# A change to a kernel

A Trainium2 kernel in Tile. Each change is traced through the code before it is run; then its result is given, and at the end why.

## The inputs

From the reference program:

~~~python
D_MODEL = 1024
BATCH = 1
SEQ = 512
DEPTH = 1
SSD_EXPAND = 2
D_SSD = SSD_EXPAND * D_MODEL
SSD_HEADDIM = 64
SSD_HEADS = D_SSD // SSD_HEADDIM
SSD_GROUPS = 8
SSD_STATE = 128
SSD_CONV = 4
SSD_CHUNK = 128
D_XBC = D_SSD + 2 * SSD_GROUPS * SSD_STATE
POOL_WINDOWS = (2, 4, 8, 16)
POOL_GROUPS = len(POOL_WINDOWS)
D_POOL = D_MODEL
POOL_GDIM = D_POOL // POOL_GROUPS
N_BRANCHES = 2
SPLIT_OFFSETS = (D_SSD, D_SSD + D_XBC, D_SSD + D_XBC + SSD_HEADS, D_SSD + D_XBC + SSD_HEADS + D_POOL)
D_IN_PROJ = D_SSD + D_XBC + SSD_HEADS + D_POOL + N_BRANCHES * D_MODEL
N_EXPERTS = 64
TOP_K = 8
N_EXPERT_GROUPS = 8
EXPERTS_PER_GROUP = N_EXPERTS // N_EXPERT_GROUPS
TOPK_GROUPS = 4
D_EXPERT = 256
D_SHARED = 256
ROUTED_SCALE = 2.5
MOE_BLOCK = 128
N_ADA = 6
EPS = 1e-6
kernel_name = 'hybrid_ssd_pool_moe_block'
~~~

The reference program's inputs, by name, type and shape:

~~~text
x: float32 [1, 512, 1024]
c: float32 [1, 1024]
w_ada: float32 [1, 1024, 6144]
b_ada: float32 [1, 6144]
norm_mix_g: float32 [1, 1024]
w_in: float32 [1, 1024, 9248]
conv_w: float32 [1, 4, 4096]
conv_b: float32 [1, 4096]
dt_bias: float32 [1, 32]
A_log: float32 [1, 32]
D_skip: float32 [1, 32]
ssd_norm_g: float32 [1, 2048]
pool_w: float32 [1, 4, 256, 256]
pool_scale: float32 [1, 1024]
w_br_ssd: float32 [1, 2048, 1024]
w_br_pool: float32 [1, 1024, 1024]
w_out: float32 [1, 1024, 1024]
norm_ffn_g: float32 [1, 1024]
w_router: float32 [1, 1024, 64]
router_bias: float32 [1, 64]
we_gate: float32 [1, 64, 1024, 256]
we_up: float32 [1, 64, 1024, 256]
we_down: float32 [1, 64, 256, 1024]
ws_gate: float32 [1, 1024, 256]
ws_up: float32 [1, 1024, 256]
ws_down: float32 [1, 256, 1024]
final_norm_g: float32 [1024]
~~~

## The kernel

This version passes the check below. Parts that the changes do not touch are left out, as marked.

~~~python
from contextlib import ExitStack
import numpy as np
import concourse.bass as bass
import concourse.bacc as bacc
import concourse.tile as tile
from concourse import mybir
from concourse.bass_utils import run_bass_kernel_spmd
from concourse.masks import make_identity
from concourse._compat import with_exitstack
F32 = mybir.dt.float32
F32R = mybir.dt.float32r
BF16 = mybir.dt.bfloat16
I32 = mybir.dt.int32
AF = mybir.ActivationFunctionType
ALU = mybir.AluOpType
AX = mybir.AxisListType
PSUM = bass.MemoryType.PSUM
DRAM = bass.MemoryType.DRAM
P = 128
T = 512
NT = 4
D = 1024
NK = 8
H = 32
G = 8
E = 64
EPS = 1e-6
OFF_Z, OFF_X, OFF_B, OFF_C, OFF_DT, OFF_XP, OFF_G = 0, 2048, 4096, 5120, 6144, 6176, 7200
WINDOWS = (2, 4, 8, 16)
class Ctx:
    pass
def split(k, raw, h, l):
    nc = k.nc
    nc.scalar.copy(h, raw)
    nc.vector.tensor_sub(l, raw, h.bitcast(F32))
def load_unit(k, pairs, n=2048):
    nc = k.nc
    raw = k.raw.tile([P, 2048], F32, name="raw", tag="raw")[:, :n]
    for view, src in pairs:
        nc.sync.dma_start(view(raw), src)
    h = k.hp.tile([P, 2048], F32R, name="wh", tag="wh")[:, :n]
    l = k.lp.tile([P, 2048], F32R, name="wl", tag="wl")[:, :n]
    split(k, raw, h, l)
    return h, l
def mm3(k, out, sh, sl, mh, ml, first, last):
    nc = k.nc
    nc.tensor.matmul(out, sh, mh, start=first, stop=False)
    nc.tensor.matmul(out, sh, ml, start=False, stop=False)
    nc.tensor.matmul(out, sl, mh, start=False, stop=last)
def rsqrt_mean(k, out, ss, n):
    nc = k.nc
    nc.gpsimd.tensor_scalar(out, ss, 1.0 / n, EPS, op0=ALU.mult, op1=ALU.add)
    nc.gpsimd.tensor_tensor(out, out, k.mhalf[:, :out.shape[1]], op=ALU.pow)
def constants(k):
    nc, cp, a = k.nc, k.c1, k.a
    k.ident = k.const.tile([P, P], F32, name="ident")
    make_identity(nc, k.ident)
    k.ones = cp.tile([P, P], F32, name="ones")
    nc.vector.memset(k.ones, 1.0)
    k.mhalf = k.const.tile([P, NT], F32, name="mhalf")
    nc.vector.memset(k.mhalf, -0.5)
    k.triU = k.const.tile([P, P], F32, name="triU")
    nc.gpsimd.affine_select(k.triU, k.ones, pattern=[[1, P]], compare_op=ALU.is_ge, fill=0.0, base=0, channel_multiplier=-1)
    k.sufL = cp.tile([P, P], F32, name="sufL")
    nc.gpsimd.affine_select(k.sufL, k.ones, pattern=[[-1, P]], compare_op=ALU.is_gt, fill=0.0, base=0, channel_multiplier=1)
    k.sufR = cp.tile([P, P], F32R, name="sufR")
    nc.vector.tensor_copy(k.sufR, k.sufL)
    k.cw = cp.tile([P, 128], F32, name="cw")
    k.cb = cp.tile([P, 32], F32, name="cb")
    rec = cp.tile([P, 16], F32, name="rec")
    nc.gpsimd.iota(rec, pattern=[[1, 16]], base=1, channel_multiplier=0, allow_small_or_imprecise_dtypes=True)
    k.rec = cp.tile([P, 16], F32, name="recip")
    nc.vector.reciprocal(k.rec, rec)
def parameters(k):
    nc, cp, a = k.nc, k.c1, k.a
    k.ng = cp.tile([P, 16], F32, name="ng")
    k.psc = cp.tile([P, 8], F32, name="psc")
    with nc.allow_non_contiguous_dma(reason="small per-channel parameters"):
        nc.sync.dma_start(k.ng.rearrange("p (g j) -> p g j", j=2), a.ssd_norm_g[0].rearrange("(g p j) -> p g j", g=G, j=2))
        nc.sync.dma_start(k.psc.rearrange("p (g j) -> p g j", j=2), a.pool_scale[0].rearrange("(g p j) -> p g j", g=4, j=2))
    def rowb(src, n, name):
        t = cp.tile([P, n], F32, name=name)
        nc.sync.dma_start(t, src.partition_broadcast(P))
        return t
    k.dtb = rowb(a.dt_bias[0], H, "dtb")
    k.negA = rowb(a.A_log[0], H, "negA")
    k.dsk = rowb(a.D_skip[0], H, "dsk")
def ada_acc(k, acc, u):
    nc = k.nc
    w = k.raw.tile([P, 2048], F32, name="raw", tag="raw")
    wv = w.rearrange("p (k f) -> p k f", k=NK)
    nc.sync.dma_start(wv, k.a.w_ada[0].rearrange("(p k) f -> p k f", k=NK)[:, :, u * 256:(u + 1) * 256])
    nc.vector.tensor_scalar(acc, wv[:, 0, :], k.cact[:, 0:1], None, op0=ALU.mult)
    for i in range(1, NK):
        nc.vector.scalar_tensor_tensor(acc, wv[:, i, :], k.cact[:, i:i + 1], acc, op0=ALU.mult, op1=ALU.add)
def ada_row(k, u):
    nc, pool = k.nc, k.wk
    acc = pool.tile([P, 256], F32, name="adacc")
    ada_acc(k, acc, u)
    br = pool.tile([1, 256], F32, name="adab")
    nc.gpsimd.dma_start(br, k.a.b_ada[:, u * 256:(u + 1) * 256])
    ps = k.tr.tile([P, 512], F32, name="tr", tag="tr")
    nc.tensor.matmul(ps[0:1, :256], k.ones[:, 0:1], acc, start=True, stop=True)
    row = pool.tile([1, 256], F32, name="adar")
    nc.vector.tensor_add(row, ps[0:1, :256], br)
    nc.gpsimd.dma_start(k.modrow[:, (u - 8) * 256:(u - 7) * 256], row)
def z_tile(k, t, h, l, zs):
    nc = k.nc
    ps = k.mm.tile([P, 512], F32, name="mm", tag="mm")
    ts_ = slice(t * P, (t + 1) * P)
    for kk in range(NK):
        mm3(k, ps[:, :256], k.uh[:, kk, ts_], k.ul[:, kk, ts_], h[:, kk, :], l[:, kk, :], kk == 0, kk == NK - 1)
    nc.scalar.activation(zs[:, t, :], ps[:, :256], AF.Silu)
def first_unit(k, pool):
# ... lines 115 to 117 left out
    cin = pool.tile([P, NK], F32, name="cin")
    nc.sync.dma_start(cin, a.c[0].rearrange("(p k) -> p k", k=NK))
    xs, chunks = [], []
    def big():
        return pool.tile([P, 2048], F32, name="big", bufs=6)
    for t in range(0, NT, 2):
        pair = big().rearrange("p (t d) -> p t d", t=2)
        for i in range(2):
            nc.sync.dma_start(pair[:, i, :], a.x[0, (t + i) * P:(t + i + 1) * P, :])
            xs.append(pair[:, i, :])
    def chunk(kk):
        if kk < NK:
            w = big().rearrange("p (k s f) -> p k s f", k=NK, s=2)
            for s in range(2):
                nc.sync.dma_start(w[:, :, s, :], adav[:, :, s * D + kk * P:s * D + (kk + 1) * P])
            chunks.append(w)
    chunk(0)
    z0 = pool.tile([P, NK, 288], F32, name="z0")
# ... lines 136 to 138 left out
    x0 = k.raw.tile([P, 2048], F32, name="raw", tag="raw")
# ... lines 140 to 142 left out
    rows = pool.tile([56, P], F32, name="rows")
# ... lines 144 to 146 left out
    k.cact = k.c1.tile([P, NK], F32, name="cact")
    nc.scalar.activation(k.cact, cin, AF.Silu)
    constants(k)
    ss = pool.tile([P, NT], F32, name="pss")
    inv = pool.tile([P, NT], F32, name="pinv")
    xT = pool.tile([P, NK, T], F32, name="xT")
    sq = pool.tile([P, D], F32, name="psq")
    def stat(t):
        if t < NT:
            nc.scalar.activation(sq, xs[t], AF.Square, accum_out=ss[:, t:t + 1])
            rsqrt_mean(k, inv[:, t:t + 1], ss[:, t:t + 1], D)
            nc.vector.tensor_scalar(xs[t], xs[t], inv[:, t:t + 1], None, op0=ALU.mult)
    stat(0)
    for t in range(NT):
        stat(t + 1)
        for hf in range(2):
            ps = k.tr.tile([P, 512], F32, name="tr", tag="tr")
            for q in range(4):
                c = (hf * 4 + q) * P
                nc.tensor.transpose(ps[:, q * P:(q + 1) * P], xs[t][:, c:c + P], k.ident)
            o = xT[:, hf * 4:hf * 4 + 4, t * P:(t + 1) * P]
            pv = ps.rearrange("p (q t) -> p q t", q=4)
            if hf == 0:
                nc.scalar.copy(o, pv)
            else:
# ... lines 172 to 174 left out
    par = pool.tile([P, 56], F32, name="par")
    ps = k.tr.tile([P, 512], F32, name="tr", tag="tr")
# ... lines 177 to 179 left out
    z0h = pool.tile([P, NK, 288], F32R, name="z0h")
    z0l = pool.tile([P, NK, 288], F32R, name="z0l")
    x0h = k.hp.tile([P, 2048], F32R, name="wh", tag="wh").rearrange("p (k f) -> p k f", k=NK)
    x0l = k.lp.tile([P, 2048], F32R, name="wl", tag="wl").rearrange("p (k f) -> p k f", k=NK)
    zps = [(k.mm if t < 3 else k.sd).tile([P, 512], F32, name="zacc", tag="mm" if t < 3 else "sd") for t in range(NT)]
    k.xps = [k.sd.tile([P, 512], F32, name="xacc", tag="sd") for _ in range(2)]
    mods = []
    def ada(kk):
        if kk == NK:
            return
        w = chunks[kk]
        cols = k.tr.tile([P, 512], F32, name="tr", tag="tr")
        half = pool.tile([P, 4, P], F32, name="half", bufs=2)
# ... lines 193 to 197 left out
        prod = pool.tile([P, NK, P], F32, name="prod")
        nc.vector.tensor_mul(prod, w[:, :, 1, :], k.cact[:, :, None].to_broadcast([P, NK, P]))
        acc = pool.tile([P, P], F32, name="pacc", bufs=2)
        nc.vector.tensor_reduce(acc, prod.rearrange("p k f -> p f k"), axis=AX.X, op=ALU.add)
        nc.tensor.matmul(cols[:, 0:1], half[:, 0], k.ones[:, 0:1], start=False, stop=True)
        nc.tensor.matmul(cols[:, 1:2], acc, k.ones[:, 0:1], start=True, stop=True)
        mods.append(cols)
    def modulated(kk):
        mod = pool.tile([P, 2], F32, name="modc", bufs=2)
        nc.vector.tensor_add(mod, mods[kk][:, :2], par[:, kk:kk + 9:8])
        acol = pool.tile([P, 1], F32, name="acol", bufs=2)
        nc.vector.scalar_tensor_tensor(acol, mod[:, 1:2], 1.0, par[:, 16 + kk:17 + kk], op0=ALU.add, op1=ALU.mult)
        uf = pool.tile([P, T], F32, name="uf", bufs=2)
        nc.scalar.activation(uf, xT[:, kk, :], AF.Identity, bias=mod[:, 0:1], scale=acol)
        nc.scalar.copy(k.uh[:, kk, :], uf)
        return uf
    ada(0)
    split(k, z0, z0h, z0l)
    for kk in range(NK):
# ... lines 217 to 221 left out
        if kk == 1:
            cwr = pool.tile([P, P], F32, name="cwr")
# ... lines 224 to 234 left out
    ps = k.tr.tile([P, 512], F32, name="tr", tag="tr")
    nc.tensor.transpose(ps[:, :P], cwr, k.ident)
    nc.vector.tensor_copy(k.cw, ps[:, :P])
    k.zs0 = k.zp.tile([P, NT, 256], F32, name="zs", tag="zs")
# ... lines 239 to 241 left out
def decays(k, pool):
# ... lines 243 to 245 left out
    e = pool.tile([P, n], F32, name="spe")
    nc.vector.scalar_tensor_tensor(e, v, -1.0, v, op0=ALU.mult, op1=ALU.min)
    nc.scalar.activation(e, e, AF.Exp)
    w = pool.tile([P, n], F32, name="spw")
# ... lines 250 to 252 left out
    w2 = pool.tile([P, n], F32, name="spw2")
    nc.vector.tensor_mul(w2, w, w)
    s = pool.tile([P, n], F32, name="sps")
# ... lines 256 to 262 left out
    av = pool.tile([P, NT, H], F32, name="av")
    nc.vector.scalar_tensor_tensor(av, k.dt, -1.0, k.negA[:, None, :].to_broadcast([P, NT, H]), op0=ALU.mult, op1=ALU.mult)
    avr = pool.tile([P, NT, H], F32R, name="avr")
# ... lines 266 to 268 left out
    ps = k.tr.tile([P, 512], F32, name="tr", tag="tr")
    af = av.rearrange("p t h -> p (t h)")
    for i, (m, o) in enumerate(((k.triU, k.ecs), (k.sufL, k.dec), (k.ones, k.cdec))):
        nc.tensor.matmul(ps[:, i * n:(i + 1) * n], m, af, start=True, stop=True)
        nc.scalar.activation(o.rearrange("p t h -> p (t h)"), ps[:, i * n:(i + 1) * n], AF.Exp)
def conv_block(k, ps, blk, out):
    nc = k.nc
    cv = k.wk.tile([P, T], F32, name="cv", bufs=2)
    nc.scalar.activation(cv, ps, AF.Identity, bias=k.cb[:, blk:blk + 1], scale=k.cw[:, 96 + blk:97 + blk])
    for sft in (1, 2, 3):
        j = 3 - sft
        nc.vector.scalar_tensor_tensor(cv[:, sft:], ps[:, :T - sft], k.cw[:, j * 32 + blk:j * 32 + blk + 1], cv[:, sft:],
                                       op0=ALU.mult, op1=ALU.add)
    nc.scalar.activation(out, cv, AF.Silu)
def project_T(k, wh, wl, sl):
    ps = k.mm.tile([P, 512], F32, name="mm", tag="mm")
    for kk in range(NK):
        mm3(k, ps, wh[:, kk, sl], wl[:, kk, sl], k.uh[:, kk, :], k.ul[:, kk, :], kk == 0, kk == NK - 1)
    return ps
def w_in_unit(k, c0):
    wv = k.a.w_in[0].rearrange("(k p) f -> p k f", p=P)
    v3 = lambda t: t.rearrange("p (k f) -> p k f", k=NK)
    h, l = load_unit(k, [(v3, wv[:, :, c0:c0 + 256])])
    return v3(h), v3(l)
def w_in_unit2(k, c0, c1):
    wv = k.a.w_in[0].rearrange("(k p) f -> p k f", p=P)
    v3 = lambda t: t.rearrange("p (k f) -> p k f", k=NK)
    h, l = load_unit(k, [(lambda t: v3(t)[:, :, 0:128], wv[:, :, c0:c0 + 128]),
                         (lambda t: v3(t)[:, :, 128:256], wv[:, :, c1:c1 + 128])])
    return v3(h), v3(l)
def branch_out(k, wrows, yh, yl, acc, first):
    nc = k.nc
# ... lines 301 to 303 left out
    for db in range(8):
        ps = k.mm.tile([P, 512], F32, name="mm", tag="mm")
# ... lines 306 to 314 left out
def ssd_project(k, g, r):
# ... lines 316 to 319 left out
    r.xsT = wk.tile([P, 2, T], F32, name="xsT", bufs=2)
# ... lines 321 to 324 left out
    r.BT = wk.tile([P, T], F32, name="BT", bufs=2)
    r.CT = wk.tile([P, T], F32, name="CT", bufs=2)
# ... lines 327 to 332 left out
    else:
        zh, zl = w_in_unit(k, OFF_Z + g * 256)
        r.zs = k.zp.tile([P, NT, 256], F32, name="zs", tag="zs")
# ... lines 336 to 339 left out
def ssd_scan(k, g, r):
# ... lines 341 to 343 left out
    xsr = wk.tile([P, NT, 4, 64], F32, name="xsr")
    xdt = wk.tile([P, NT, 4, 64], F32, name="xdt")
    xdec = wk.tile([P, 3, 4, 64], F32, name="xdec")
    for hf in range(2):
        ps = k.tr.tile([P, 512], F32, name="tr", tag="tr")
        for q in range(2):
            t = hf * 2 + q
            for m in range(2):
                nc.tensor.transpose(ps[:, q * 256 + m * P:q * 256 + (m + 1) * P], xsT[:, m, t * P:(t + 1) * P], k.ident)
        pv = ps.rearrange("p (t h d) -> p t h d", t=2, h=4)
        th = slice(hf * 2, hf * 2 + 2)
        nc.vector.tensor_mul(xdt[:, th], pv, k.dt[:, th, h4, None].to_broadcast([P, 2, 4, 64]))
        nc.scalar.copy(xsr[:, th], pv)
# ... lines 357 to 359 left out
    Bt = wk.tile([P, 3, P], F32, name="Bt")
    ps = k.tr.tile([P, 512], F32, name="tr", tag="tr")
# ... lines 362 to 364 left out
    cbm = wk.tile([P, NT, P], F32, name="cbm")
    ps = k.tr.tile([P, 512], F32, name="tr", tag="tr")
# ... lines 367 to 372 left out
    def decay(c):
        mh = wk.tile([P, 4, P], F32R, name="movh", bufs=1)
        ml = wk.tile([P, 4, P], F32R, name="movl", bufs=1)
        nc.vector.tensor_mul(mh, tri, k.ah[:, c, h4, None].to_broadcast([P, 4, P]))
        nc.vector.tensor_mul(ml, tri, k.al[:, c, h4, None].to_broadcast([P, 4, P]))
        ps = k.sd.tile([P, 512], F32, name="sd", tag="sd")
        nc.tensor.matmul(ps, k.sufR, mh.rearrange("p h l -> p (h l)"), start=True, stop=False)
        nc.tensor.matmul(ps, k.sufR, ml.rearrange("p h l -> p (h l)"), start=False, stop=True)
        Lt = wk.tile([P, 4, P], F32, name="Lt", bufs=2)
        nc.scalar.activation(Lt.rearrange("p h l -> p (h l)"), ps, AF.Exp)
        nc.vector.tensor_mul(Lt, Lt, cbm[:, c, None, :].to_broadcast([P, 4, P]))
        Lts.append(Lt)
    prev = [None] * NT
    def state(c):
        st = k.sd.tile([P, 512], F32, name="sd", tag="sd")
        nc.tensor.matmul(st[:, :256], Bt[:, c, :], xdec[:, c].rearrange("p h d -> p (h d)"), start=True, stop=True)
        pr = wk.tile([P, 4, 64], F32, name="prev", bufs=2)
        sv = st[:, :256].rearrange("p (h d) -> p h d", h=4)
        if c == 0:
            nc.vector.tensor_copy(pr, sv)
        else:
            nc.vector.tensor_mul(pr, prev[c], k.cdec[:, c, h4, None].to_broadcast([P, 4, 64]))
            nc.vector.tensor_add(pr, pr, sv)
        prev[c + 1] = pr
    y = wk.tile([P, NT, 4, 64], F32, name="y")
    ss = wk.tile([P, NT], F32, name="yss", bufs=2)
    inv = wk.tile([P, NT], F32, name="yinv", bufs=2)
    def out(c):
        Lt = Lts[c]
        yd = k.sd.tile([P, 512], F32, name="sd", tag="sd")
# ... lines 403 to 408 left out
        if c > 0:
            yo = wk.tile([P, 4, 64], F32, name="yo", bufs=2)
# ... lines 411 to 414 left out
        sq = wk.tile([P, 256], F32, name="ysq", tag="xpad")
# ... lines 416 to 438 left out
    r.yh = wk.tile([P, 2, T], F32R, name="yTh")
    r.yl = wk.tile([P, 2, T], F32R, name="yTl")
    yv = y.rearrange("p c h (d j) -> p c j (h d)", j=2)
    for j in range(2):
        ps = k.tr.tile([P, 512], F32, name="tr", tag="tr")
# ... lines 444 to 448 left out
def pool_group(k, gi):
# ... lines 450 to 452 left out
    ph = wk.tile([P, 2, T], F32R, name="plh")
    pl = wk.tile([P, 2, T], F32R, name="pll")
    for m in range(2):
        ps = project_T(k, xh, xl, slice(m * P, (m + 1) * P))
        xp = wk.tile([P, 16 + T], F32, name="xpad")
        nc.gpsimd.memset(xp[:, :16], 0.0)
        nc.scalar.copy(xp[:, 16:], ps)
        s = wk.tile([P, 16 + T], F32, name="pls", tag="cv", bufs=2)
        s2 = wk.tile([P, 16 + T], F32, name="pls2", tag="cv", bufs=2)
# ... lines 462 to 475 left out
    yh = wk.tile([P, 2, T], F32R, name="pTh")
    yl = wk.tile([P, 2, T], F32R, name="pTl")
    yield
    for j in range(2):
        ps = k.mm.tile([P, 512], F32, name="mm", tag="mm")
# ... lines 481 to 487 left out
def weave(dense, thin, ratio):
    dense, n = iter(dense), 0
    for _ in dense:
        n += 1
        if n >= ratio:
            n -= ratio
            next(thin, None)
    for _ in thin:
        pass
# ... lines 497 to 499 left out
    def dense(g):
        if g + 1 < G:
            yield from ssd_project(k, g + 1, rs[g + 1])
        if g > 0:
            yield from branch_out(k, a.w_br_ssd[0, (g - 1) * 256:g * 256, :], rs[g - 1].yh, rs[g - 1].yl, k.ys, g == 1)
        ada_row(k, 8 + 2 * g)
        ada_row(k, 9 + 2 * g)
        if g % 2 == 1:
            yield from pool_group(k, g // 2)
# ... lines 509 to 514 left out
def merge(k, mg):
    nc = k.nc
    mh = mg.tile([P, NK, T], F32R, name="mh")
    ml = mg.tile([P, NK, T], F32R, name="ml")
    for i in range(4):
# ... lines 520 to 522 left out
        for h, l, y in ((sh, sl, k.ys), (qh, ql, k.yp)):
            g = k.xg[2 * (i % 2) + len(ga)].rearrange("p (m t) -> p m t", m=2)
            for m in range(2):
                nc.scalar.activation(g[:, m, :], project_T(k, h, l, slice(m * P, (m + 1) * P)), AF.Sigmoid)
                nc.vector.tensor_mul(g[:, m, :], g[:, m, :], y[:, 2 * i + m, :])
            ga.append(g)
        for m in range(2):
            nc.vector.tensor_add(ga[0][:, m, :], ga[0][:, m, :], ga[1][:, m, :])
            split(k, ga[0][:, m, :], mh[:, 2 * i + m, :], ml[:, 2 * i + m, :])
    return mh, ml
def mix_out(k, mg, mh, ml):
    nc, a = k.nc, k.a
# ... lines 535 to 537 left out
    acc = [pool.tile([P, 512], F32, name="mix", tag=tag) for pool, tag in banks]
    def product(wh, wl, i, j, t, n):
        ts_, ns = slice(t * P, (t + 1) * P), slice(n * 512, n * 512 + 512)
        mm3(k, acc[2 * t + n], mh[:, 2 * i + j, ts_], ml[:, 2 * i + j, ts_], wh[:, j, ns], wl[:, j, ns],
            i + j == 0, i == 3 and j == 1)
# ... lines 543 to 562 left out
                rsqrt_mean(k, inv, inv, D)
                nc.vector.scalar_tensor_tensor(mx, k.hs[:, t, :], inv, k.a2, op0=ALU.mult, op1=ALU.mult)
                nc.vector.tensor_add(mx, mx, k.sh2)
                nc.sync.dma_start(k.u2d[t * P:(t + 1) * P, :], mx)
                nc.sync.dma_start(k.hsd[t * P:(t + 1) * P, :], k.hs[:, t, :])
def rowb(k, pool, src, name):
    t = pool.tile([P, D], F32, name=name)
    k.nc.gpsimd.dma_start(t, src.partition_broadcast(P))
    return t
def ffn_rows(k, fp, tmp):
    nc, a = k.nc, k.a
    k.g1 = rowb(k, tmp, k.modrow[0, 0:D], "g1")
    k.sh2 = rowb(k, fp, k.modrow[0, D:2 * D], "sh2")
    k.a2 = rowb(k, fp, k.modrow[0, 2 * D:3 * D], "a2")
    gf = k.xg[4]
    nc.gpsimd.dma_start(gf, a.norm_ffn_g[0].partition_broadcast(P))
    nc.vector.scalar_tensor_tensor(k.a2, k.a2, 1.0, gf, op0=ALU.add, op1=ALU.mult)
    k.wr = fp.tile([P, NK, E], F32, name="wr")
    nc.gpsimd.dma_start(k.wr, a.w_router[0].rearrange("(p k) e -> p k e", k=NK))
    k.inv2 = fp.tile([P, NT], F32, name="inv2")
    k.rb = fp.tile([P, E], F32, name="rb")
    nc.gpsimd.dma_start(k.rb, a.router_bias[0].partition_broadcast(P))
def ffn_norm(k, sp):
    nc = k.nc
    lg = k.ix.tile([P, NT, E], F32, name="lg", tag="ix")
    for t in range(NT):
        uf = sp.tile([P, NK, P], F32, name="uf2")
        ts_ = slice(t * P, (t + 1) * P)
        turn(k, k.xg[t], (k.u2h[:, :, ts_], k.u2l[:, :, ts_]), uf)
        for kk in range(NK):
            nc.tensor.matmul(lg[:, t, :], uf[:, kk, :], k.wr[:, kk, :], start=kk == 0, stop=kk == NK - 1)
    return lg
def route(k, rp, lg):
    nc, a, mp = k.nc, k.a, k.keep
    sc = rp.tile([P, NT, E], F32, name="sc")
    nc.scalar.activation(sc, lg, AF.Sigmoid)
    ch = rp.tile([P, NT, E], F32, name="ch")
    nc.vector.tensor_add(ch, sc, k.rb[:, None, :].to_broadcast([P, NT, E]))
    top = rp.tile([P, NT * 8, 8], F32, name="top")
    chg = ch.rearrange("p t (g j) -> p (t g) j", j=8)
    for i in range(NT * 8):
        nc.vector.max(top[:, i, :], chg[:, i, :])
    gs = rp.tile([P, NT, 8], F32, name="gsc")
    nc.vector.tensor_add(gs.rearrange("p t g -> p (t g)"), top[:, :, 0], top[:, :, 1])
    low = rp.tile([P, 8, 8], F32, name="low")
    nc.gpsimd.memset(low, 1.0)
    nc.gpsimd.affine_select(low, low, pattern=[[1, 8], [-1, 8]], compare_op=ALU.is_gt, fill=0.0, base=0, channel_multiplier=0)
    gt = rp.tile([P, NT, 8, 8], F32, name="gt")
    eq = rp.tile([P, NT, 8, 8], F32, name="eq")
    other = gs[:, :, None, :].to_broadcast([P, NT, 8, 8])
    mine = gs[:, :, :, None].to_broadcast([P, NT, 8, 8])
    nc.vector.tensor_tensor(gt, other, mine, op=ALU.is_gt)
    nc.vector.tensor_tensor(eq, other, mine, op=ALU.is_equal)
    nc.vector.tensor_mul(eq, eq, low[:, None, :, :].to_broadcast([P, NT, 8, 8]))
    nc.vector.tensor_add(gt, gt, eq)
    rank = rp.tile([P, NT * 8], F32, name="rank")
    nc.vector.tensor_reduce(rank, gt.rearrange("p t g j -> p (t g) j"), axis=AX.X, op=ALU.add)
    gm = rp.tile([P, NT * 8], F32, name="gm")
    nc.vector.tensor_scalar(gm, rank, 4.0, None, op0=ALU.is_lt)
    pen = rp.tile([P, NT * 8], F32, name="pen")
    nc.vector.tensor_scalar(pen, gm, -1.0, 3.0e38, op0=ALU.add, op1=ALU.mult)
    nc.vector.tensor_mul(chg, chg, gm[:, :, None].to_broadcast([P, NT * 8, 8]))
    nc.vector.tensor_add(chg, chg, pen[:, :, None].to_broadcast([P, NT * 8, 8]))
    rep = rp.tile([P, NT, E], F32, name="rep")
    best = rp.tile([P, NT, 8], F32, name="best")
    for t in range(NT):
        nc.vector.max(best[:, t, :], ch[:, t, :])
        nc.vector.match_replace(rep[:, t, :], best[:, t, :], ch[:, t, :], -3.3e38)
    sel = rp.tile([P, NT, E], F32, name="sel")
    nc.vector.tensor_tensor(sel, rep, ch, op=ALU.is_lt)
    selb = rp.tile([P, NT, E], BF16, name="selb")
    nc.vector.tensor_copy(selb, sel)
    pos = k.ix.tile([P, NT + 1, E], F32, name="pos", tag="ix")
    onesb = rp.tile([P, P], BF16, name="onesb")
    nc.vector.memset(onesb, 1.0)
    befb = rp.tile([P, P], BF16, name="befb")
    nc.vector.tensor_sub(befb, k.triU, k.ident)
    for t in range(NT):
        for q in range(t):
            nc.tensor.matmul(pos[:, t, :], onesb, selb[:, q, :], start=q == 0, stop=False)
        nc.tensor.matmul(pos[:, t, :], befb, selb[:, t, :], start=t == 0, stop=True)
    for q in range(NT):
        nc.tensor.matmul(pos[:, NT, :], onesb, selb[:, q, :], start=q == 0, stop=q == NT - 1)
    k.posm = mp.tile([P, NT, E], F32, name="posm")
    nc.vector.scalar_tensor_tensor(k.posm, pos[:, 0:NT, :], 1.0, sel, op0=ALU.add, op1=ALU.mult)
    nc.vector.tensor_scalar(k.posm, k.posm, -1.0, None, op0=ALU.add)
    cnt = rp.tile([P, E], F32, name="cnt")
    nc.vector.tensor_copy(cnt, pos[:, NT, :])
    k.cnt = mp.tile([P, E], I32, name="counts")
    nc.vector.tensor_copy(k.cnt, cnt)
    cm = rp.tile([P, 1], F32, name="cm")
    nc.vector.tensor_reduce(cm, cnt, axis=AX.X, op=ALU.max)
    k.rare = mp.tile([P, 1], I32, name="rare")
    nc.vector.tensor_scalar(k.rare, cm, 2.0 * P, None, op0=ALU.is_gt)
    w = k.wn = mp.tile([P, NT, E], F32, name="wts")
    nc.vector.tensor_mul(w, sc, sel)
    ws = rp.tile([P, NT], F32, name="wsum")
    nc.vector.tensor_reduce(ws, w, axis=AX.X, op=ALU.add)
    nc.vector.reciprocal(ws, ws)
    nc.vector.tensor_mul(w, w, ws[:, :, None].to_broadcast([P, NT, E]))
    nc.vector.tensor_scalar(w, w, 2.5, None, op0=ALU.mult)
    pc = rp.tile([P, 1], F32, name="pc")
    nc.gpsimd.iota(pc, pattern=[[0, 1]], base=0, channel_multiplier=1, allow_small_or_imprecise_dtypes=True)
    k.V = mp.tile([P, NT, E, 5], BF16, name="V")
    nc.vector.tensor_copy(k.V[:, :, :, 0], pc[:, :, None].to_broadcast([P, NT, E]))
    for t in range(NT):
        nc.gpsimd.memset(k.V[:, t, :, 1], float(128 * t - 4096))
    split_bf16(k, rp, w, [k.V[:, :, :, 2 + i] for i in range(3)])
def split_bf16(k, pool, x, parts):
    nc = k.nc
    rest = pool.tile(list(x.shape), F32, name="rest")
    for i, o in enumerate(parts):
        nc.vector.tensor_copy(o, x)
        if i < 2:
            nc.vector.tensor_sub(rest, x, o)
            x = rest
def slot_onehot(k, pm, nb, eng):
    oh = k.wp.tile([P, NT, nb, P], BF16, name="oh", bufs=2)
    for t in range(NT):
        eng.tensor_scalar(oh[:, t], k.iota[:, :nb, :], pm[:, t:t + 1], None, op0=ALU.is_equal)
    return oh
def slot_rows(k, oh, vv, nb):
    nc, wp = k.nc, k.wp
    ps = k.ix.tile([P, nb, 8], F32, name="ixp", tag="ix")
    for b in range(nb):
        for t in range(NT):
            nc.tensor.matmul(ps[:, b, 0:5], oh[:, t, b, :], vv[:, t, :], start=t == 0, stop=t == NT - 1)
    fx = wp.tile([P, nb, 8], F32, name="fx", bufs=2)
    nc.vector.tensor_copy(fx[:, :, 0:5], ps[:, :, 0:5])
    idx = wp.tile([P, nb], I32, name="idx", bufs=8)
    nc.vector.scalar_tensor_tensor(idx, fx[:, :, 0], 4096.0, fx[:, :, 1], op0=ALU.add, op1=ALU.add)
    wt = wp.tile([P, nb], F32, name="wt", bufs=8)
    nc.vector.tensor_reduce(wt, fx[:, :, 2:5], axis=AX.X, op=ALU.add)
    return idx, wt
def gather(k, idx, b, xg, n=P):
    k.nc.gpsimd.indirect_dma_start(out=xg[:n], out_offset=None, in_=k.u2d, bounds_check=T - 1, oob_is_err=False,
                                   in_offset=bass.IndirectOffsetOnAxis(ap=idx[0][:n, b:b + 1], axis=0))
    return xg
def turn(k, src, x, full=None):
    nc = k.nc
    xv = src.rearrange("p (q k) -> p k q", k=NK)
    for hf in range(2):
        ps = k.xt.tile([P, 512], F32, name="xt", tag="xt")
        for q in range(4):
            nc.tensor.transpose(ps[:, q * P:(q + 1) * P], xv[:, hf * 4 + q, :], k.ident)
        ks = slice(hf * 4, hf * 4 + 4)
        pv = ps.rearrange("p (q t) -> p q t", q=4)
        if full is not None:
            nc.scalar.copy(full[:, ks, :], pv)
        nc.scalar.copy(x[0][:, ks, :], pv)
        nc.vector.tensor_sub(x[1][:, ks, :], pv, x[0][:, ks, :].bitcast(F32))
    return x
def split_pair(hp, lp):
    return (hp.tile([P, 2048], F32R, name="wh", tag="wh"), lp.tile([P, 2048], F32R, name="wl", tag="wl"))
def raw_tile(k):
    k.nu += 1
    return k.raws[(k.nu - 1) % len(k.raws)].tile([P, 2048], F32, name="raw", tag="raw")
class Unit:
    def __init__(self, k):
        self.raw = raw_tile(k)
    def split(self, k, pair):
        self.h, self.l = pair
        split(k, self.raw, *pair)
def load_gu(k, gate, up):
    gv, uv = (w.rearrange("(p k) f -> p k f", k=NK) for w in (gate, up))
    units = []
    for hf in range(2):
        unit = Unit(k)
        rv = unit.raw.rearrange("p (k s f) -> p k s f", k=4, s=2)
        k.nc.sync.dma_start(rv[:, :, 0, :], gv[:, hf * 4:hf * 4 + 4, :])
        k.nc.sync.dma_start(rv[:, :, 1, :], uv[:, hf * 4:hf * 4 + 4, :])
        units.append(unit)
    return units
def load_down(k, down):
    unit = Unit(k)
    k.nc.sync.dma_start(unit.raw.rearrange("p (j d) -> p j d", j=2), down.rearrange("(p j) d -> p j d", j=2))
    return unit
def gate_up_mm(k, x, units, ps=None, halves=(0, 1)):
    xh, xl = x
    if ps is None:
        ps = k.gu.tile([P, 512], F32, name="gu", tag="gu")
    for hf in halves:
        h, l = units[hf].h, units[hf].l
        for q in range(4):
            kk = hf * 4 + q
            sl = slice(q * 512, q * 512 + 512)
            mm3(k, ps, xh[:, kk, :], xl[:, kk, :], h[:, sl], l[:, sl], kk == 0, kk == NK - 1)
    return ps
def gate_act(k, ps):
    nc = k.nc
    hid = k.wp.tile([P, 256], F32, name="hid", bufs=2)
    nc.scalar.activation(hid, ps[:, :256], AF.Silu)
    nc.vector.tensor_mul(hid, hid, ps[:, 256:])
    return hid
def down_in(k, hid, hx):
    nc = k.nc
    hv = hid.rearrange("p (q j) -> p j q", j=2)
    ps = k.ht.tile([P, 2, P], F32, name="ht", tag="ht")
    for j in range(2):
        nc.tensor.transpose(ps[:, j, :], hv[:, j, :], k.ident)
    nc.scalar.copy(hx[0], ps)
    nc.vector.tensor_sub(hx[1], ps, hx[0].bitcast(F32))
    return hx
def down_half(k, hx, unit, n):
    hh, hl = hx
    wh, wl = unit.h, unit.l
    ps = k.yo.tile([P, 512], F32, name="yo", tag="yo")
    for j in range(2):
        sl = slice(j * D + n * 512, j * D + n * 512 + 512)
        mm3(k, ps, hh[:, j, :], hl[:, j, :], wh[:, sl], wl[:, sl], j == 0, j == 1)
    return ps
def down(k, hx, unit, n, y, w=None):
    ps = down_half(k, hx, unit, n)
    o = y[:, n * 512:(n + 1) * 512]
    if w is None:
        k.nc.scalar.copy(o, ps)
    else:
        k.nc.scalar.activation(o, ps, AF.Copy, scale=w)
def scatter(k, idx, b, y, n=P):
    k.nc.gpsimd.indirect_dma_start(out=k.Y, out_offset=bass.IndirectOffsetOnAxis(ap=idx[0][:n, b:b + 1], axis=0), in_=y[:n],
                                   in_offset=None, bounds_check=T - 1, oob_is_err=False, compute_op=ALU.add)
def whole_block(k, xg, idx, b, gu, dn, xT, hx):
    hid = gate_act(k, gate_up_mm(k, turn(k, xg, xT), gu))
    down_in(k, hid, hx)
    for n in range(2):
        down(k, hx, dn, n, k.yl[0], idx[1][:, b:b + 1])
    scatter(k, idx, b, k.yl[0])
def shared_expert(k, sp, gu, dn):
    nc = k.nc
    x = [tuple(u[:, :, t * P:(t + 1) * P] for u in (k.u2h, k.u2l)) for t in range(NT)]
    ps = [(k.gu if t < 2 else k.yo).tile([P, 512], F32, name="gus", tag="gu" if t < 2 else "yo") for t in range(NT)]
    for t in range(NT):
        gate_up_mm(k, x[t], gu, ps[t], (0,))
    dn.split(k, split_pair(k.hp, k.lp))
    hx = [tuple(u[:, 0:2, t * P:(t + 1) * P] for u in (k.u2h, k.u2l)) for t in range(NT)]
    for t in range(NT):
        gate_up_mm(k, x[t], gu, ps[t], (1,))
        if t > 0:
            down_in(k, hid, hx[t - 1])
        hid = gate_act(k, ps[t])
    down_in(k, hid, hx[NT - 1])
    for t in range(NT):
        y = k.yl[t % 2]
        for n in range(2):
            down(k, hx[t], dn, n, y)
        nc.sync.dma_start(k.Y[t * P:(t + 1) * P, :], y)
def experts(k, shared):
    nc, tc, a = k.nc, k.tc, k.a
    ET = mybir.EngineType
    idx, xg, gu, dn, oh, counts = {}, {}, {}, {}, {}, {}
    def load(e):
        if e < E:
            gu[e] = load_gu(k, a.we_gate[0, e], a.we_up[0, e])
            dn[e] = load_down(k, a.we_down[0, e])
        elif e == E:
            k.hs2 = [token_pair(k, k.hsd, t) for t in (0, 2)]
        else:
            k.rows = raw_tile(k).rearrange("p (j d) -> p j d", j=2)
            nc.sync.dma_start(k.rows[:, 0, :], k.modrow[0, 3 * D:4 * D].partition_broadcast(P))
            nc.sync.dma_start(k.rows[:, 1, :], a.final_norm_g.partition_broadcast(P))
    def onehot(e):
        if e < E:
            oh[e] = slot_onehot(k, k.posm[:, :, e], 2, nc.vector if e < 5 else nc.gpsimd)
    def index(e):
        if e < E:
            idx[e] = slot_rows(k, oh.pop(e), k.V[:, :, e, :], 2)
    def count(e, engines=(ET.Pool,)):
        if (e, engines) not in counts:
            counts[e, engines] = nc.values_load(k.cnt[0:1, e:e + 1], min_val=0, max_val=T, engines=engines)
        return counts[e, engines]
    def sized(n, rows, move):
        if len(rows) == 1:
            return move(rows[0])
        mid = len(rows) // 2
        with tc.If(n <= rows[mid - 1]) as some:
            sized(n, rows[:mid], move)
        with some.Else():
            sized(n, rows[mid:], move)
    def first(e, move):
        sized(count(e), (16, 32, 48, 64, 80, 96, 112, P), move)
    def second(e, move):
        n = count(e)
        with tc.If(n > P):
            with tc.If(n <= P + 64) as some:
                move(64)
            with some.Else():
                move(P)
    def fetch(e):
        if e < E:
            xg[e] = k.xg[e % 3]
            first(e, lambda n: gather(k, idx[e], 0, xg[e], n))
    def fetch_over(e):
        if e < E:
            second(e, lambda n: gather(k, idx[e], 1, k.xg[3 + e % 2], n))
    load(0)
    for e in range(4):
        onehot(e)
        index(e)
    for e in range(3):
        xg[e] = gather(k, idx[e], 0, k.xg[e])
    shared()
    onehot(4)
    gu[0][0].split(k, k.gu0w[0])
    gu[0][1].split(k, k.gu1w)
    load(1)
    turn(k, xg[0], k.xT[0])
    with tc.manual_schedule():
        fetch_over(0)
        fetch_over(1)
        for e in range(E):
            more = e + 1 < E
            xT, xnext = k.xT[e % 2], k.xT[(e + 1) % 2]
            hx, hlast = k.hx[e % 2], k.hx[(e + 1) % 2]
            fetch(e + 3)
            def last_down(n):
                if e > 0:
                    down(k, hlast, dn[e - 1], n, k.yl[(e + 1) % 2], idx[e - 1][1][:, 0:1])
            def splits():
                if more:
                    gu[e + 1][0].split(k, k.gu0w[(e + 1) % 2])
                dn[e].split(k, k.dnw[e % 2])
            with tc.If(count(e, (ET.PE, ET.Activation, ET.DVE)) <= P) as big:
                g0 = gate_up_mm(k, xT, gu[e])
                splits()
                hid = gate_act(k, g0)
                if more:
                    turn(k, xg[e + 1], xnext)
                    gu[e + 1][1].split(k, k.gu1w)
                last_down(0)
                last_down(1)
                down_in(k, hid, hx)
            with big.Else():
                turn(k, k.xg[3 + e % 2], xnext)
                g0 = gate_up_mm(k, xT, gu[e])
                splits()
                hid = gate_act(k, g0)
                g1 = gate_up_mm(k, xnext, gu[e])
                hid1 = gate_act(k, g1)
                down_in(k, hid, hx)
                if more:
                    turn(k, xg[e + 1], xnext)
                last_down(0)
                down_in(k, hid1, k.hx[2])
                last_down(1)
                if more:
                    gu[e + 1][1].split(k, k.gu1w)
                for n in range(2):
                    down(k, k.hx[2], dn[e], n, k.yl[e % 2], idx[e][1][:, 1:2])
            fetch_over(e + 2)
            if e > 0:
                first(e - 1, lambda n: scatter(k, idx[e - 1], 0, k.yl[(e - 1) % 2], n))
            second(e, lambda n: scatter(k, idx[e], 1, k.yl[e % 2], n))
            load(e + 2)
            index(e + 4)
            onehot(e + 5)
        e = E - 1
        for n in range(2):
            down(k, k.hx[e % 2], dn[e], n, k.yl[e % 2], idx[e][1][:, 0:1])
        first(e, lambda n: scatter(k, idx[e], 0, k.yl[e % 2], n))
def rare_blocks(k):
    nc, tc, a = k.nc, k.tc, k.a
    r = nc.values_load(k.rare[0:1, 0:1], min_val=0, max_val=1)
    with tc.If(r):
        with nc.allow_non_contiguous_dma(reason="positions by expert, in the rare case"):
            for t in range(NT):
                nc.gpsimd.dma_start(k.pmd[:, :, t].rearrange("e p -> p e"), k.posm[:, t, :])
                nc.gpsimd.dma_start(k.pmd[:, :, NT + t].rearrange("e p -> p e"), k.wn[:, t, :])
        with tc.For_i(0, E, 1) as e:
            es = bass.ds(e, 1)
            gu = load_gu(k, a.we_gate[0, es].rearrange("o d f -> (o d) f"), a.we_up[0, es].rearrange("o d f -> (o d) f"))
            dn = load_down(k, a.we_down[0, es].rearrange("o d f -> (o d) f"))
            for u, pair in zip(gu + [dn], (k.gu0w[0], k.gu1w, k.dnw[0])):
                u.split(k, pair)
            pk = k.wp.tile([P, 2 * NT], F32, name="pk")
            nc.sync.dma_start(pk, k.pmd[es].rearrange("o p t -> (o p) t"))
            vv = k.wp.tile([P, NT, 5], BF16, name="vv")
            nc.vector.tensor_copy(vv[:, :, 0:2], k.V[:, :, 0, 0:2])
            split_bf16(k, k.wp, pk[:, NT:], [vv[:, :, 2 + i] for i in range(3)])
            for b in (2, 3):
                pm = k.wp.tile([P, NT], F32, name="pmb", bufs=2)
                nc.vector.tensor_scalar(pm, pk[:, :NT], -128.0 * b, None, op0=ALU.add)
                idx = slot_rows(k, slot_onehot(k, pm, 1, nc.vector), vv, 1)
                whole_block(k, gather(k, idx, 0, k.xg[3]), idx, 0, gu, dn, k.xT[0], k.hx[0])
def token_pair(k, src, t):
    v = raw_tile(k).rearrange("p (i d) -> p i d", i=2)
    k.nc.sync.dma_start(v, src[t * P:(t + 2) * P, :].rearrange("(i p) d -> p i d", i=2))
    return v
def finish(k, out):
    nc = k.nc
    ys = [token_pair(k, k.Y, t) for t in (0, 2)]
    ss = k.wp.tile([P, NT], F32, name="oss")
    inv = k.wp.tile([P, NT], F32, name="oinv")
    for t in range(NT):
        acc = ys[t // 2][:, t % 2, :]
        nc.vector.tensor_mul(acc, acc, k.rows[:, 0, :])
        (nc.gpsimd if t % 2 == 0 else nc.vector).tensor_add(acc, acc, k.hs2[t // 2][:, t % 2, :])
        o = k.xg[t]
        nc.scalar.activation(o, acc, AF.Square, accum_out=ss[:, t:t + 1])
        rsqrt_mean(k, inv[:, t:t + 1], ss[:, t:t + 1], D)
        nc.vector.scalar_tensor_tensor(o, acc, inv[:, t:t + 1], k.rows[:, 1, :], op0=ALU.mult, op1=ALU.mult)
        nc.scalar.dma_start(out[0, t * P:(t + 1) * P, :], o)
@with_exitstack
def block_kernel(ctx, tc, a, out):
    nc = tc.nc
    k = Ctx()
    k.nc, k.tc, k.a = nc, tc, a
    ent = ctx.enter_context
    dram = ent(tc.tile_pool(name="dram", bufs=1, space=DRAM))
    k.modrow = dram.tile([1, 4096], F32, name="modrow")
    k.u2d = dram.tile([T, D], F32, name="u2d")
    k.hsd = dram.tile([T, D], F32, name="hsd")
    k.Y = dram.tile([T, D], F32, name="Y")
    k.pmd = dram.tile([E, P, 2 * NT], F32, name="pmd")
    k.const = ent(tc.tile_pool(name="const", bufs=1))
    k.raw = ent(tc.tile_pool(name="raw", bufs=2))
    k.hp = ent(tc.tile_pool(name="hp", bufs=2))
    k.lp = ent(tc.tile_pool(name="lp", bufs=2))
    with ExitStack() as p1:
        k.mm = p1.enter_context(tc.tile_pool(name="mm", bufs=3, space=PSUM))
        k.tr = p1.enter_context(tc.tile_pool(name="tr", bufs=2, space=PSUM))
        k.sd = p1.enter_context(tc.tile_pool(name="sd", bufs=3, space=PSUM))
        k.c1 = p1.enter_context(tc.tile_pool(name="c1", bufs=1))
        for n in ("dt", "ah", "al", "ecs", "dec", "cdec"):
            setattr(k, n, k.c1.tile([P, NT, H], F32, name="c_" + n))
        up = p1.enter_context(tc.tile_pool(name="up", bufs=1))
        k.uh = up.tile([P, NK, T], F32R, name="uh")
        k.ul = up.tile([P, NK, T], F32R, name="ul")
        k.wkstack = ExitStack()
        k.zp = k.wkstack.enter_context(tc.tile_pool(name="zp", bufs=2, side="right"))
        with tc.tile_pool(name="pro", bufs=1) as pro:
            with tc.manual_schedule():
                first_unit(k, pro)
                decays(k, pro)
        accp = p1.enter_context(tc.tile_pool(name="accp", bufs=1))
        k.ys = accp.tile([P, NK, T], F32, name="ys")
        k.yp = accp.tile([P, NK, T], F32, name="yp")
        k.wk = k.wkstack.enter_context(tc.tile_pool(name="wk", bufs=1))
        mixer(k)
        k.wkstack.close()
        hsp = ent(tc.tile_pool(name="hsp", bufs=1, side="right"))
        k.xg = [hsp.tile([P, D], F32, name=f"xg{i}") for i in range(5)]
        k.keep = ent(tc.tile_pool(name="keep", bufs=1, side="right"))
        fr = ExitStack()
        frp = fr.enter_context(tc.tile_pool(name="frp", bufs=1, side="right"))
        k.hs = frp.tile([P, NT, D], F32, name="hs")
        with tc.tile_pool(name="mg", bufs=1) as mg:
            ffn_rows(k, frp, mg)
            mh, ml = merge(k, mg)
            mix_out(k, mg, mh, ml)
    k.xt = ent(tc.tile_pool(name="xt", bufs=2, space=PSUM))
    k.gu = ent(tc.tile_pool(name="gu", bufs=2, space=PSUM))
    k.ht = ent(tc.tile_pool(name="ht", bufs=1, space=PSUM))
    k.yo = ent(tc.tile_pool(name="yo", bufs=2, space=PSUM))
    k.ix = ent(tc.tile_pool(name="ix", bufs=1, space=PSUM))
    with ExitStack() as p2:
        raw2 = p2.enter_context(tc.tile_pool(name="raw2", bufs=2))
        k.wp = p2.enter_context(tc.tile_pool(name="wp", bufs=1))
        k.raws = [k.raw, k.raw, raw2, raw2]
        k.nu = 0
        k.yl = [k.wp.tile([P, D], F32, name=f"yl{i}") for i in range(2)]
        k.xT = [tuple(k.wp.tile([P, NK, P], F32R, name=f"x{n}{i}") for n in "hl") for i in range(2)]
        k.hx = [tuple(k.wp.tile([P, 2, P], F32R, name=f"h{n}{i}") for n in "hl") for i in range(3)]
        spx = ExitStack()
        sp = spx.enter_context(tc.tile_pool(name="sp", bufs=1))
        iot = sp.tile([P, 2, P], F32, name="iotaf")
        nc.gpsimd.iota(iot, pattern=[[P, 2], [1, P]], base=0, channel_multiplier=0, allow_small_or_imprecise_dtypes=True)
        k.iota = k.keep.tile([P, 2, P], BF16, name="iota")
        nc.vector.tensor_copy(k.iota, iot)
        k.u2h = sp.tile([P, NK, T], F32R, name="u2h")
        k.u2l = sp.tile([P, NK, T], F32R, name="u2l")
        sgu = load_gu(k, a.ws_gate[0], a.ws_up[0])
        sdn = load_down(k, a.ws_down[0])
        for u in sgu:
            u.split(k, split_pair(k.hp, k.lp))
        with tc.tile_pool(name="fnp", bufs=1) as fnp:
            lg = ffn_norm(k, fnp)
        rp = spx.enter_context(tc.tile_pool(name="rp", bufs=1))
        route(k, rp, lg)
        def shared():
            shared_expert(k, rp, sgu, sdn)
            spx.close()
            fr.close()
            hp2 = p2.enter_context(tc.tile_pool(name="hp2", bufs=3))
            lp2 = p2.enter_context(tc.tile_pool(name="lp2", bufs=3))
            raw3 = p2.enter_context(tc.tile_pool(name="raw3", bufs=2))
            raw4 = p2.enter_context(tc.tile_pool(name="raw4", bufs=2))
            k.raws, k.nu = [raw3, raw3, raw4, raw4, raw2, raw2, k.raw, k.raw], 0
            k.dnw = [split_pair(k.hp, k.lp) for _ in range(2)]
            k.gu0w = [split_pair(hp2, lp2) for _ in range(2)]
            k.gu1w = split_pair(hp2, lp2)
        experts(k, shared)
        rare_blocks(k)
        finish(k, out)
def kernel(**inputs):
    nc = bacc.Bacc("TRN2", target_bir_lowering=False, num_devices=1)
    a, arrays = Ctx(), {}
    for name, value in inputs.items():
        value = np.asarray(value)
        t = nc.dram_tensor(f"in_{name}_dram", value.shape, mybir.dt.from_np(value.dtype), kind="ExternalInput")
        setattr(a, name, t.ap())
        arrays[f"in_{name}_dram"] = value
    out = nc.dram_tensor("out_0_dram", inputs["x"].shape, F32, kind="ExternalOutput").ap()
    with tile.TileContext(nc) as tc:
        block_kernel(tc, a, out)
    nc.finalize()
    return run_bass_kernel_spmd(nc, [arrays], core_ids=[0]).results[0]["out_0_dram"]
~~~

## The check

Each version is built for the chip and then run in the instruction-level simulator with its race detector on. The run must end, and the outputs must be finite and agree with the reference within bounds. A version can fail by a data race, a semaphore race, a deadlock, NaN or inf, wrong values, a read of memory that it has not written, or a refusal by the build. The simulator fills memory that was never written with NaN and refuses most reads of bytes that still belong to an earlier tile. Tile gives a tile its slot at its first write; tiles of one tag take their slots in the order in which the code first writes them, while other ready work may be reordered; a deadlock over slots is found when the kernel is built. The race detector takes semaphore waits and drains, with what follows from them, as order. Queue order serves between TensorE's matmuls and transposes, except in the row-tile case below; on another engine it does not order a compute instruction's write after an earlier compute instruction's read, whatever the distance. It also counts as data races, when nothing orders them, two engines on one PSUM bank and 32-partition quadrant, reads included; two matmuls from different row tiles of one tiling mode into one bank and quadrant; and two Pool instructions in which different Q7 cores both read or both write the same 16 partitions, the cores being counted from each operand's start partition. A wait on an engine's compute instruction covers its earlier compute instructions. Most reads of SBUF or PSUM bytes last written under another tensor's name are refused, padding included.

## Change 1, to the kernel above

~~~diff
--- before.py
+++ after.py
@@ -723,18 +723,16 @@
     def split(self, k, pair):
         self.h, self.l = pair
         split(k, self.raw, *pair)
-def load_gu(k, gate, up):
+def load_gu(k, gate, up, units=None):
     gv, uv = (w.rearrange("(p k) f -> p k f", k=NK) for w in (gate, up))
-    units = []
-    for hf in range(2):
-        unit = Unit(k)
+    units = units or [Unit(k), Unit(k)]
+    for hf, unit in enumerate(units):
         rv = unit.raw.rearrange("p (k s f) -> p k s f", k=4, s=2)
         k.nc.sync.dma_start(rv[:, :, 0, :], gv[:, hf * 4:hf * 4 + 4, :])
         k.nc.sync.dma_start(rv[:, :, 1, :], uv[:, hf * 4:hf * 4 + 4, :])
-        units.append(unit)
     return units
-def load_down(k, down):
-    unit = Unit(k)
+def load_down(k, down, unit=None):
+    unit = unit or Unit(k)
     k.nc.sync.dma_start(unit.raw.rearrange("p (j d) -> p j d", j=2), down.rearrange("(p j) d -> p j d", j=2))
     return unit
 def gate_up_mm(k, x, units, ps=None, halves=(0, 1)):
@@ -811,9 +809,14 @@
     ET = mybir.EngineType
     idx, xg, gu, dn, oh, counts = {}, {}, {}, {}, {}, {}
     def load(e):
-        if e < E:
+        if e < 4:
             gu[e] = load_gu(k, a.we_gate[0, e], a.we_up[0, e])
             dn[e] = load_down(k, a.we_down[0, e])
+        elif e < E:
+            gu[e], dn[e] = [Unit(k), Unit(k)], Unit(k)
+            with tc.If(count(e, (ET.SP,)) > 0):
+                load_gu(k, a.we_gate[0, e], a.we_up[0, e], gu[e])
+                load_down(k, a.we_down[0, e], dn[e])
         elif e == E:
             k.hs2 = [token_pair(k, k.hsd, t) for t in (0, 2)]
         else:
~~~

### Trace

1. The diff, hunk by hunk.
- Hunk 1a, `load_gu`: it takes an optional `units`. Both `Unit(k)` objects are made before the DMAs instead of one per trip. It touches the "raw" tag in the pools of `k.raws`, the counter `k.nu` and the SP queue.
- Hunk 1b, `load_down`: it takes an optional `unit`. The DMA and its shapes are the same.
- Hunk 2, `load(e)` in `experts`: experts 0 to 3 load unconditionally. Experts 4 to 63 make three `Unit`s outside a new `tc.If(count(e, (ET.SP,)) > 0)` and issue five DMAs inside it, with no `Else`. This adds a `values_load` of `k.cnt[0:1, e:e + 1]` on SP.

2. Does making both units first change which pool a tile comes from? `raw_tile` does `k.nu += 1` and takes `k.raws[(k.nu - 1) % len(k.raws)]`. The order was gu0, gu1, dn, and `[Unit(k), Unit(k)], Unit(k)` evaluates in that order too. The callers in `block_kernel` and `rare_blocks` pass no `units` and get the same tiles and DMAs. Each raw tile is still [128, 2048] fp32, 8 KiB per partition, so SBUF use does not grow.

3. Pool assignment by hand. `load(0)` runs before `shared()`, with `k.raws = [k.raw, k.raw, raw2, raw2]`. `sgu` took nu 1 and 2 (`k.raw`) and `sdn` took nu 3 (`raw2`). Expert 0 takes nu 4, 5, 6: `raw2`, `k.raw`, `k.raw`. Then `shared` sets `[raw3, raw3, raw4, raw4, raw2, raw2, k.raw, k.raw]` and nu = 0. For e ≥ 1 the indices are 3(e−1), +1, +2, modulo 8.
- e=1: raw3, raw3, raw4.
- e=2: raw4, raw2, raw2.
- e=3: k.raw, k.raw, raw3.
- e=4: 9, 10, 11 give 1, 2, 3: raw3, raw4, raw4.
- e=32: 93, 94, 95 give 5, 6, 7: raw2, k.raw, k.raw.
- e=63: 186, 187, 188 give 2, 3, 4: raw4, raw4, raw2.

Every pool has `bufs=2`. By e=3 the eight slots have all been written, so each tile from e=4 on lands on bytes that an earlier raw tile wrote.

4. Is the new count read after its write? `route` writes `nc.vector.tensor_copy(k.cnt, cnt)` into the `keep` pool, and `route(k, rp, lg)` precedes `experts(k, shared)`. `load(e + 2)` is called at the end of trip e, so the first new load is `count(4, (ET.SP,))` at trip 2 and the last is `count(63, (ET.SP,))` at trip 61. Columns 4 to 63 lie inside [128, 64]. The key `(e, engines)` keeps the SP value apart from the Pool and PE/ACT/DVE values. Tile tracks the read of `k.cnt` after the DVE write, which is the last write to it.

5. Does the condition reach the engines in the block? The five instructions inside are all `k.nc.sync.dma_start`, and the value is loaded for `ET.SP`, so engine and register match. Source and destination dtypes are both fp32, so no cast is asked of HWDGE. The 60 new values are each used at one branch. How many registers SP has for them, the Trainium skill does not say.

6. Can slots deadlock with the first write inside the `If`? At trip 2, `load(4)` needs a raw3 slot and both raw4 slots.
- raw3 held gu[1][0], gu[1][1], then dn[3]. The slot needed is the one of gu[1][1], which is split in trip 0 by `gu[e + 1][1].split`.
- raw4 held dn[1], split in trip 1, and gu[2][0], split in trip 1.

All these readers come before the `If` in program order, so no cycle forms from the printed lines. The neighbours on SP are the previous `load` and the next one, and neither waits on anything later.

7. Who reads the raw tiles, and under what condition? For expert e the readers are in trips e−1 and e:
- `gu[e + 1][0].split(k, k.gu0w[(e + 1) % 2])` inside `splits()`, guarded only by the Python `more`.
- `gu[e + 1][1].split(k, k.gu1w)`, guarded by the same `more`.
- `dn[e].split(k, k.dnw[e % 2])`, with no guard.

All three appear in both arms of `tc.If(count(e, ...) <= P)`. A count of 0 satisfies `<= P`, so the first arm runs. `split` does `nc.scalar.copy(h, raw)` and `nc.vector.tensor_sub(l, raw, ...)` over all 2048 columns. The reads are unconditional while the only writes are now conditional on `count > 0`.

8. The skipped case followed through. Take expert 4 with count 0. Trip 2 skips five DMAs. Trip 3 runs `gu[4][0].split`, and ACT reads the raw3 tile whose bytes were last written as gu[1][1]'s tile. The tile never got its own write, and the simulator refuses a read of bytes that still belong to an earlier tile. That is a stale-read failure at the first `nc.scalar.copy(h, raw)` for the first empty expert, on every schedule. It comes before any matmul could carry the values further. On the arithmetic alone the stale weights are finite, and the empty slots have `idx` = 0 + 4096 + 0 = 4096, beyond `bounds_check=T - 1`, so the scatter would drop them. That guard protects the output but not the read.

9. Does an empty expert occur? There are 512 tokens × 8 picks = 4096 assignments over 64 experts, a mean of 64. With independent, even routing an empty expert would be very unlikely. The printed lines point to skew instead.
- `sized(count(e), (16, 32, ..., P), move)` has a size for 16 rows or fewer.
- `second` handles counts above 128.
- `k.rare` handles counts above `2.0 * P` = 256, four times the mean.

Routing also has components common to all tokens. `k.rb` is one bias per expert, `k.sh2` is added to every token's row in `mix_out`, and `gm` masks half the groups per token (`rank` < 4). A group that is seldom chosen, or an expert with a low common score, can get no token among 60 candidates. The input draw is not printed, so the counts cannot be formed. The fault in step 8 is certain given one zero count in experts 4 to 63, and absent otherwise.

10. The case with all counts above zero. Every `If` is taken, the DMAs match the passing version, and the results are the same. What remains is the DMA completion wait across a block that could be skipped. Tile generates it, and the printed lines show no hand-written semaphore that the branch would unbalance. `load(E)` and `load(E + 1)` keep their branches at trips 62 and 63, so `k.hs2` and `k.rows` are still written unconditionally.

11. Weighing. One fault is visible in the code: unconditional splits of raw tiles whose loads are skipped when the count is 0. It is independent of schedule but depends on the data. The heavy provision for uneven counts and the shared terms in the router scores make at least one empty expert among 60 more likely than not. A build refusal over a tile first written inside an `If` and read outside, or over SP registers, is possible but no printed line shows it. A pass follows if no expert from 4 to 63 is empty. The forecast is a refused read of another tile's bytes at `nc.scalar.copy(h, raw)` in the split of the first empty expert.

Verdict before the run: it reads memory that it has not written, or goes out of bounds (chance of passing: 30 in 100).

### Result

The version read memory that it had not written, or went out of bounds.

~~~text
RuntimeError: Attempt to read data for sbuf tensor raw_11148 (id: 923) accessed memory that's potentially conflicting with
  - raw_10126 (line 719, id: 894)
~~~

## Trying a fix

Steps 7 and 8 found this fault: the splits read a raw tile whose load is skipped at count 0. Here `raw_11148` (id 923) is the unwritten tile; `raw_10126` (id 894), created at line 719 in `raw_tile`, is the possible owner of its bytes. The message names no expert.

~~~diff
--- before.py
+++ after.py
@@ -858,4 +858,11 @@
         if e < E:
             second(e, lambda n: gather(k, idx[e], 1, k.xg[3 + e % 2], n))
+    cores = (ET.PE, ET.Activation, ET.DVE)
+    def split_used(e, unit, pair):
+        if e < 4:
+            unit.split(k, pair)
+        else:
+            with tc.If(count(e, cores) > 0):
+                unit.split(k, pair)
     load(0)
     for e in range(4):
@@ -883,7 +890,9 @@
             def splits():
                 if more:
-                    gu[e + 1][0].split(k, k.gu0w[(e + 1) % 2])
-                dn[e].split(k, k.dnw[e % 2])
-            with tc.If(count(e, (ET.PE, ET.Activation, ET.DVE)) <= P) as big:
+                    split_used(e + 1, gu[e + 1][0], k.gu0w[(e + 1) % 2])
+                split_used(e, dn[e], k.dnw[e % 2])
+            if more:
+                count(e + 1, cores)
+            with tc.If(count(e, cores) <= P) as big:
                 g0 = gate_up_mm(k, xT, gu[e])
                 splits()
@@ -891,5 +900,5 @@
                 if more:
                     turn(k, xg[e + 1], xnext)
-                    gu[e + 1][1].split(k, k.gu1w)
+                    split_used(e + 1, gu[e + 1][1], k.gu1w)
                 last_down(0)
                 last_down(1)
@@ -909,5 +918,5 @@
                 last_down(1)
                 if more:
-                    gu[e + 1][1].split(k, k.gu1w)
+                    split_used(e + 1, gu[e + 1][1], k.gu1w)
                 for n in range(2):
                     down(k, k.hx[2], dn[e], n, k.yl[e % 2], idx[e][1][:, 1:2])
~~~

Every raw read of experts 4 to 63 now has the same condition as its load. An empty expert multiplies by finite weights left in the persistent `gu0w`, `gu1w` and `dnw` tiles, which experts 0 to 3 have filled, and its scatter index 4096 is dropped. `count(e + 1, cores)` is loaded before the branch, so both arms hold it. The new risks are branches nested on PE, ACT and DVE, one more live register on each, and slot waits across skipped blocks. A pass is likelier than not. Chance of passing: 73 in 100.

The patched version passed the check.

The pass confirms that the splits of experts 4 to 63 can share the condition of their loads; the patched version was not run on a chip. The patch cures the fault and keeps the skipped loads. It leaves `gate_up_mm` and `last_down` to compute on old weights for an empty expert. `gate_up_mm` could not be skipped alone: `gate_act` reads its fresh PSUM tile, so it would need the same condition. In the `big.Else()` arm the guard on `dn[e]` is redundant, since the count is above `P`. No hunk was tested alone.

## Why change 1 failed

The rule is the check's: most reads of bytes last written under another tensor's name are refused. `load(e)` takes fresh tiles by `[Unit(k), Unit(k)], Unit(k)`, so a skipped load leaves them without a write of their own. Before the change, the unconditional loads protected the same splits.

On a chip (not run) only the checker likely objects: the old weights are finite, empty slots get `idx` 4096, beyond `bounds_check=T - 1`, and `wt` 0.

The trace in hindsight. Step 8 decided it, built on step 7. Step 9 guessed the empty expert from the kernel's provisions for skew, as the input draw is not printed; the result makes an empty expert among 4 to 63 very likely. It also settles step 11's doubts: the build accepted the `If`-only first write and the SP values. The patched version shows further that branches nested on PE, ACT and DVE pass the build and the run.

Step 6 holds when recounted: dn[1] takes index 2 and gu[2][0] takes index 3, both raw4, and both are split in trip 1. Step 3's pools agree as well.

To carry over. When a load is put under a runtime `tc.If` without an `Else`, list every reader of its tile and check that each is under the same condition or one that implies it, or that the tile is a long-lived one already written under that name.
